# A change to a kernel

A Trainium2 kernel in raw Bass. Each change is traced through the code before it is run; then its result is given, and at the end why.

## The inputs

From the reference program:

~~~python
D_MODEL = 1024
BATCH = 1
SEQ = 256
DEPTH = 2
DEC_BATCH = 1
DEC_SEQ = 512
PAST_LEN = 128
N_MEM = 256
HY_WIDTH = 512
HY_CONV = 3
HY_EMB = 33
HY_BANDS = (HY_EMB - 1) // 2
HY_ORDER = 64
HY_DECAY_TARGET = 1e-2
HY_FAST_PCT = 0.3
HY_SLOW_PCT = 1.5
SSM_WIDTH = 512
SSM_HEAD_DIM = 64
SSM_HEADS = SSM_WIDTH // SSM_HEAD_DIM
SSM_GROUPS = 2
SSM_STATE = 128
SSM_CONV = 5
SSM_CHUNK = 128
BC_WIDTH = SSM_GROUPS * SSM_STATE
XBC_WIDTH = SSM_WIDTH + 2 * BC_WIDTH
MIX_WIDTH = HY_WIDTH + SSM_WIDTH
IN_WIDTH = 3 * HY_WIDTH + SSM_WIDTH + XBC_WIDTH + 2 * SSM_HEADS
XA_HEADS = 4
XA_HEAD_DIM = D_MODEL // XA_HEADS
D_FF = 4 * D_MODEL
EPS = 1e-5
kernel_name = "hyena_ssd_parallel_encoder"
f32 = jnp.float32
~~~

The reference program's inputs, by name, type and shape:

~~~text
x_prompt: float32 [1, 256, 1024]
x_sample: float32 [1, 512, 1024]
mem_prompt: float32 [1, 256, 1024]
mem_sample: float32 [1, 256, 1024]
norm_mix: float32 [2, 1024]
w_in: float32 [2, 1024, 3088]
hy_conv_w: float32 [2, 3, 1536]
hy_conv_b: float32 [2, 1536]
hy_fw1: float32 [2, 33, 64]
hy_fb1: float32 [2, 64]
hy_fw2: float32 [2, 64, 64]
hy_fb2: float32 [2, 64]
hy_fw3: float32 [2, 64, 1024]
hy_fb3: float32 [2, 1024]
hy_sin_freq: float32 [2, 64]
hy_bias: float32 [2, 512]
hy_norm: float32 [2, 512]
ssm_conv_w: float32 [2, 5, 1024]
ssm_conv_b: float32 [2, 1024]
ssm_dt_bias: float32 [2, 2, 8]
ssm_A_log: float32 [2, 2, 8]
ssm_D: float32 [2, 8]
ssm_norm: float32 [2, 512]
w_out: float32 [2, 1024, 1024]
norm_xattn: float32 [2, 1024]
norm_mem: float32 [2, 1024]
w_q: float32 [2, 1024, 1024]
w_kv: float32 [2, 1024, 2048]
w_o: float32 [2, 1024, 1024]
norm_mlp: float32 [2, 1024]
w_up: float32 [2, 1024, 4096]
w_down: float32 [2, 4096, 1024]
norm_final: float32 [1024]
~~~

## The kernel

This version passes the check below. Parts that the changes do not touch are left out, as marked.

~~~python
from contextlib import ExitStack
import numpy as np
import concourse.bass as bass
from concourse import mybir
F32 = mybir.dt.float32
F32R = mybir.dt.float32r
ALU = mybir.AluOpType
ACT = mybir.ActivationFunctionType
AX = mybir.AxisListType
P = 128
DEPTH = 2
D = 1024
KT = D // P
LP, LS = 256, 512
T = LP + LS
# ... lines 16 to 23 left out
XD = D // XH
QUARTERS = 4
EPS = 1e-5
NEG = -1e30
# ... lines 28 to 37 stand in the diff
PAR = {}
for _name, _n in (("g_next", 8), ("g_xa", 8), ("g_mem", 8), ("g_mlp", 8), ("hcw", 36), ("hcb", 12),
                  ("scw", 40), ("scb", 8), ("hbias", 4), ("hnorm", 4), ("snorm", 4), ("fb1", 1),
                  ("fb2", 1), ("freq", 1), ("dtb", 16), ("alog", 16), ("D", 8), ("fw1", 64), ("fw2", 64),
# ... lines 42 to 55 left out
_rest = TWO_PI
for _ in range(3):
    _m, _e = np.frexp(_rest)
    _part = float(np.ldexp(np.round(_m * 2 ** 9) / 2 ** 9, _e)) if len(PI_PARTS) < 2 else float(np.float32(_rest))
# ... lines 60 to 66 stand in the diff
    def link(self, ins):
        ins.then_inc(self.sem, 1)
        self.n += 1
        self.eng.wait_ge(self.sem, self.base + self.n)
def build_trunk(nc, xT, memT, wstream, dft, fw3, params, consts, yT):
    ctx = ExitStack()
    with ctx:
        def sem(name):
            return ctx.enter_context(nc.semaphore(name))
        BASE = 16512
        TB = 4 * KT * T
        oX, oA, oB = BASE, BASE + TB, BASE + 3 * TB
# ... lines 79 to 81 left out
        at = [oLO + 2 * 4096]
        def place(name, shape, off, dt=F32):
            return nc.alloc_sbuf_tensor_at(name, shape, dt, offset=off)
        def small(name, shape, dt=F32):
# ... lines 86 to 89 left out
            at[0] += (n + 31) // 32 * 32
            return t
        X = place("X", [P, KT, T], oX)
        A_hi, A_lo = place("A_hi", [P, KT, T], oA, F32R), place("A_lo", [P, KT, T], oA + TB, F32R)
        B_hi, B_lo = place("B_hi", [P, KT, T], oB, F32R), place("B_lo", [P, KT, T], oB + TB, F32R)
        raw = place("raw", [P, AHEAD, D], oRAW)
        whi, wlo = place("whi", [P, 2, D], oHI, F32R), place("wlo", [P, 2, D], oLO, F32R)
# ... lines 97 to 102 stand in the diff
        rmem_bc = small("rmem_bc", [P, M2])
        stat = small("stat", [P, 4, 8])
        rcol, rmem = small("rcol", [P, 8]), small("rmem", [P, 4])
# ... lines 106 to 108 left out
        oE = (at[0] + 255) // 256 * 256
# ... lines 110 to 123 left out
        wxh, wxl = place("wxh", [P, D], oRING, F32R), place("wxl", [P, D], oRING + 4096, F32R)
# ... lines 125 to 155 left out
        relu = [place(f"relu{i}", [P, T], oE + 3072 * i) for i in range(2)]
        hidf = [place(f"hidf{i}", [P, T], oE + 6144 + 3072 * i) for i in range(2)]
        outs = place("outs", [P, KT, T], oB)
        mem_sq, mem_acc = rbc[:, 0:M2], rmem_bc[:, :]
        x_sq = place("x_sq", [P, KT, T], oB)
        q_sample = place("q_sample", [P, 4, LS // 2], oE)
# ... lines 162 to 167 stand in the diff
            return (hpa, hpb)[t in (1, 4, 5)][:, (2, 2, 0, 1, 0, 1)[t], part, :]
        def sp_(tile, part):
            return (spa, spb)[tile in (2, 3, 5)][:, (0, 1, 0, 1, 2, 2)[tile], part, :]
        xa, xb, xm = (A_hi, A_lo), (B_hi, B_lo), (m_hi, m_lo)
        G = [ctx.enter_context(nc.psum_tensor(f"G{i}", [P, 1024], F32)) for i in range(2)]
        M = [ctx.enter_context(nc.psum_tensor(f"M{i}", [P, 1024], F32)) for i in range(2)]
        PS, OUT_BANKS = (G[0], G[1], M[0]), (0, 1, 2, 1, 0, 1, 0, 1)
        MB = [M[0][:, 0:512], M[0][:, 512:1024], M[1][:, 0:512], M[1][:, 512:1024]]
        GB = [G[0][:, 0:512], G[0][:, 512:1024], G[1][:, 0:512], G[1][:, 512:1024]]
# ... lines 177 to 179 left out
        def par_(name, i=0, n=1, rows=P):
            o = PAR[name] + i
            return par[0:rows, o:o + n]
# ... lines 183 to 186 left out
        raw_in = [sem(f"raw_in{i}") for i in range(AHEAD)]
# ... lines 188 to 190 left out
        hi_done, neg_done, chunk_used = sem("hi_done"), sem("neg_done"), sem("chunk_used")
        half_used = sem("half_used")
        lo_in = [[sem(f"lo_in{s}_{h}") for h in range(2)] for s in range(2)]
        lo_first = sem("first_low_parts")
        psum_free = sem("psum_free")
# ... lines 196 to 198 left out
        xg_mix, xg_att, xg_mlp = sem("xg_mix"), sem("xg_att"), sem("xg_mlp")
# ... lines 200 to 225 left out
        m_hid, m_lod = sem("mem_hi_done"), sem("mem_lo_done")
        v_ev = sem("v_evacuated")
        sc_mm, sc_max, p_exp, p_nrm, p_t, p_tc, o_mm, o_hi, o_lo = (sem(n) for n in (
# ... lines 229 to 234 stand in the diff
        def gate_bank(t):
            return GB[t] if t < 4 else MB[t - 2]
        def tr_bank(i):
            return (GB[0], GB[1], MB[3])[i]
# ... lines 239 to 255 left out
        def _(sp):
# ... lines 257 to 259 left out
            for k in range(KT):
                sp.dma_start(X[:, k, :], xT[k * P:(k + 1) * P, :]).then_inc(x_in[k], 16)
            sp.dma_start(raw[:, 1, :], wstream[1]).then_inc(raw_in[1], 16)
            sp.dma_start(cst[:, 0:g0], consts[:, 0:g0]).then_inc(s_cst, 16)
            sp.dma_start(cst[:, g0 + KT:], consts[:, g0 + KT:]).then_inc(s_cst, 16)
            sp.dma_start(par[:, :], params[0]).then_inc(s_par, 16)
            sp.wait_ge(lo_first, 4)
# ... lines 267 to 276 stand in the diff
                sp.dma_start(fw3_fwd, fw3[L][0:66, 0:HY]).then_inc(fw3_in, 16)
# ... lines 278 to 290 stand in the diff
                        sp.wait_ge(off_add, L * 8 + 8)
                    elif u in (N_FWD, N_FWD + 1, N_FWD + 3):
                        sp.wait_ge(fk_mm, L * 12 + (2, 4, None, 8)[u - N_FWD])
                    elif u == N_FWD + 2:
                        sp.wait_ge(fw_mm, L * 6 + 2)
                    sp.dma_start(ring[:, n % 2, :], dft[n]).then_inc(ring_in[n % 2], 16)
                    if n == N_FWD + 3:
                        sp.wait_ge(ys_t, L * TT + TT)
                        for i in range(3):
                            sp.dma_start(itab[:, i, :], dft[N_INV + i]).then_inc(itab_in, 16)
# ... lines 301 to 313 stand in the diff
                sp.wait_ge(out_r, k + 1)
                sp.dma_start(yT[k * P:(k + 1) * P, :], outs[:, k, :]).then_inc(out_done, 16)
# ... lines 316 to 328 stand in the diff
                for h in range(2):
                    part = slice(h * 512, (h + 1) * 512)
                    act.wait_ge((half_used, chunk_used)[h], c + 1)
                    act.activation(wlo[:, s, part], raw[:, s, part], ACT.Copy, scale=-1.0).then_inc(neg_done, 1)
# ... lines 333 to 339 stand in the diff
                if not square_first:
                    act.activation(dst_hi[:, m, :], X[:, m, :], ACT.Copy, scale=gain).then_inc(g_hi, 1)
                act.wait_ge(acc_step, sq_n + 1)
                act.activation(sq[:, 0:T], X[:, m, :], ACT.Square).then_inc(sq_done, 1)
                if square_first:
                    act.activation(dst_hi[:, m, :], X[:, m, :], ACT.Copy, scale=gain).then_inc(g_hi, 1)
# ... lines 346 to 350 left out
            def first_chunk(s):
                act.wait_ge(raw_in[s], 16)
                for h in range(2):
                    part = slice(h * 512, (h + 1) * 512)
                    act.activation(whi[:, s, part], raw[:, s, part], ACT.Copy).then_inc(hi_done, 1)
            first_chunk(0)
            act.wait_ge(s_gain, 16)
            for m in range(KT):
                act.wait_ge(x_in[m], 16)
                act.activation(A_hi[:, m, :], X[:, m, :], ACT.Copy, scale=c_("g_first", m, m + 1)).then_inc(g_hi, 1)
# ... lines 361 to 367 stand in the diff
                act.activation(negA[:, :], par_("alog", 0, 16), ACT.Exp).then_inc(wdt_h, 1)
                for j in range(20):
                    high_part(L, C_IN + j)
                    if j == 8:
                        act.wait_ge(cum_t, L + 1)
                        act.activation(cumT[:, :, :], MB[2][:, 128:384].rearrange("p (d l) -> p d l", d=2),
                                       ACT.Copy).then_inc(cum_hi, 1)
# ... lines 375 to 435 left out
                def copy_odd(n, dst, banks):
                    half = dst.shape[2]
# ... lines 438 to 487 left out
                act.activation(acc[0:1, 0:HY], GB[2][0:1, :], ACT.Copy).then_inc(nyq, 1)
                act.activation(acc[32:33, 0:HY], GB[3][0:1, :], ACT.Copy).then_inc(nyq, 1)
                act.wait_ge(ys_c, L * TT + TT)
                for j in range(4):
                    act.activation(A_hi[:, j, :], ysf[:, j, :], ACT.Copy, scale=par_("snorm", j)).then_inc(ys_hi, 1)
# ... lines 493 to 499 stand in the diff
                    act.wait_ge(lo_in[0][h], L * (CH * 8) + C_OUT * 8)
                    act.activation(wxl[:, part], raw[:, 0, part], ACT.Copy, scale=-1.0).then_inc(neg_done, 1)
                    act.activation(wxh[:, part], raw[:, 0, part], ACT.Copy).then_inc(hi_done, 1)
# ... lines 503 to 522 left out
                for m in range(16):
                    high_part(L, C_V0 + m)
                    if m in (3, 15):
# ... lines 526 to 529 left out
                        for t in range(4):
                            act.activation(vt[:, t, h * 512:(h + 1) * 512], MB[t], ACT.Copy,
                                           scale=rmem[:, t:t + 1]).then_inc(v_ev, 1)
                def exps(h):
                    for i in range(3):
# ... lines 535 to 537 left out
                        for t in (2 * i, 2 * i + 1):
                            act.activation(prob[h % 2][:, t, :], sc_bank(t), ACT.Exp, bias=stat[:, 2, t:t + 1],
                                           scale=1.0 / 16.0, accum_out=stat[:, 3, t:t + 1]).then_inc(p_exp, 1)
# ... lines 541 to 547 left out
                for h in range(XH):
                    for i in range(3):
# ... lines 550 to 552 left out
                        act.activation(probT[h % 2][:, :, i * 256:(i + 1) * 256],
                                       tr_bank(i).rearrange("p (k t) -> p k t", k=2), ACT.Copy).then_inc(p_tc, 1)
                    if h + 1 < XH:
                        exps(h + 1)
                    for i in range(2):
                        act.wait_ge(o_mm, L * 8 + (2 * h + i + 1))
                        act.activation(B_hi[:, 2 * h + i, :], G[i][:, 256:1024], ACT.Copy).then_inc(o_hi, 1)
# ... lines 560 to 593 stand in the diff
            t, g = n // 2, n % 2
            tk = slice(t * P, (t + 1) * P)
            if n:
                pe.wait_ge(cb_c, L * 12 + n)
# ... lines 598 to 630 left out
        def _(pe):
            mm, turn = pe.matmul, pe.transpose
# ... lines 633 to 642 left out
            def tile(c, slot, t, tp, src, ready=None, hook=None, cols=SEGS, ks=(0, KT), hook_at=None, aside=False):
                if ks[0] == 0:
                    pe.wait_ge(psum_free, t + 1)
                for k in range(*ks):
                    if k in (0, 4):
# ... lines 648 to 654 stand in the diff
                        w_hi, w_lo = (w[:, k * P:(k + 1) * P] for w in (wxh, wxl))
                    for w, parts in ((w_hi, src), (w_lo, src[:1])):
                        for a, b in cols:
                            out = PS[tp][:, 256 + a:256 + b] if len(cols) == 2 else PS[tp][:, 512:1024]
                            for p in parts:
                                last = mm(out, w, p[:, k, a:b], start=(k == 0 and w is w_hi and p is parts[0]),
                                          stop=(k == KT - 1 and w is w_lo))
                    if k == 3:
                        last.then_inc(half_used, 1)
                if ks[1] == KT:
                    last.then_inc(chunk_used, 1)
# ... lines 666 to 675 left out
            for L in range(DEPTH):
                def project(j, ready=None, hook=None, hook_at=None):
                    tile(L * CH + j, j % 2, L * TILES + j, j % 2, xa, ready, hook, hook_at=hook_at)
                def hidden(i):
                    if i == 1:
                        pe.wait_ge(s_par, L * 16 + 16)
                        pe.wait_ge(ring_in[0], ring_value(L, N_FEAT))
                        pe.wait_ge(st_rbc, L * 4 + 1)
                        wgt, src_ = par_("fw1", 0, P, 33), ring[0:33, 0, :]
                    else:
                        pe.wait_ge(f_sin, L * 2 + 1)
                        wgt, src_ = par_("fw2", 0, P, 64), acc[0:64, :]
                    for a, b in SEGS:
                        last = mm(M[1][:, 256 + a:256 + b], wgt, src_[:, a:b], start=True, stop=True)
                    last.then_inc(f_mm, 1)
# ... lines 691 to 1013 left out
                with pe.Fori(1, KT // 2) as i:
                    for s in range(2):
                        tile(L * CH + i * 2 + (C_O + s), s, L * TILES + i * 2 + (T_O + s), s, xb)
                def up(c, t, first):
                    for m in range(8):
                        hook = (lambda: stat_bcast(L * NORMS + 5, rcol)) if first and m == 1 else None
                        tile(c + m, m % 2, t + m, m % 2, xa, (xg_mlp, L * KT) if first and m == 0 else None, hook)
# ... lines 1021 to 1034 stand in the diff
            last.then_inc(st_sum, 1)
        @block.vector
        def _(dve):
            ch = Chain(dve, v_step)
            link = ch.link
            tt, ts, stt = dve.tensor_tensor, dve.tensor_scalar, dve.scalar_tensor_tensor
            def f(ap):
                return ap.bitcast(F32)
# ... lines 1043 to 1064 left out
            def residual(c, t, tp, m, dst=None, gain=None, ready=None, n_hi=None, n_sq=None, square_first=False):
                dve.wait_ge(chunk_used, c + 1)
                dve.wait_ge(psum_free, t + 2)
                tt(X[:, m, :], X[:, m, :], PS[tp][:, 256:1024], ALU.add).then_inc(psum_free, 1)
                if dst is None:
                    return
                dve.wait_ge(psum_free, t + 3)
                if square_first:
                    add_square(n_sq, m)
                dve.wait_ge(g_hi, n_hi + 1)
                stt(out=dst[1][:, m, :], in0=X[:, m, :], scalar=gain, in1=f(dst[0][:, m, :]),
                    op0=ALU.mult, op1=ALU.subtract).then_inc(ready, 1)
                if not square_first:
# ... lines 1078 to 1083 stand in the diff
                    part = slice(h * 512, (h + 1) * 512)
                    dve.wait_ge(hi_done, 2 * s + h + 1)
                    tt(wlo[:, s, part], raw[:, s, part], f(whi[:, s, part]), ALU.subtract).then_inc(lo_first, 1)
            first_low(0)
# ... lines 1088 to 1092 left out
            for m in range(1, KT):
                dve.wait_ge(pre_sq, m + 1)
                ins = tt(acc[:, 0:T], x_sq[:, 0, :] if m == 1 else acc[:, 0:T], x_sq[:, m, :], ALU.add)
                if m < KT - 1:
                    link(ins)
                else:
# ... lines 1099 to 1107 stand in the diff
                for i in range(2):
                    link(dve.memset(pad[i][:, 0:2], 0.0))
                    link(dve.memset(pad[i][:, 2 + LP:4 + LP], 0.0))
                    link(dve.memset(pad[i][:, 4 + T:6 + T], 0.0))
                def conv(j, i, taps, w, bias, dst, unpadded=None):
                    dve.wait_ge(chunk_used, L * CH + (j + 1))
# ... lines 1114 to 1117 left out
                    n, first = T + 2, 2 - taps // 2
# ... lines 1119 to 1245 left out
                def pair(a, b):
                    link(tt(a, a, b, ALU.add))
                    return stt(out=b, in0=b, scalar=-2.0, in1=a, op0=ALU.mult, op1=ALU.add)
# ... lines 1249 to 1340 left out
                def hyena(a, b, banks, odd, n):
                    half = (b - a) // 2
# ... lines 1343 to 1423 left out
                for m in range(KT):
                    residual(L * CH + (C_O + m), L * TILES + (T_O + m), m % 2, m, xa, par_("g_mlp", m), xg_mlp,
                             L * 24 + (16 + m), L * 24 + (8 + m))
                def mlp_up(c, t, h):
                    for m in range(8):
                        dve.wait_ge(chunk_used, c + (m + 1))
                        stt(out=relu[m % 2][:, :], in0=G[m % 2][:, 256:1024], scalar=0.0, in1=rbc[:, :],
# ... lines 1431 to 1452 stand in the diff
            dve.wait_ge(s_par, DEPTH * 16 + 16)
            for k in range(KT):
                stt(out=outs[:, k, :], in0=X[:, k, :], scalar=par_("g_next", k), in1=rbc[:, :],
# ... lines 1456 to 1461 left out
def weight_stream(i):
    out = []
    for n in range(DEPTH):
        w_in, w_kv, up, down = i["w_in"][n], i["w_kv"][n], i["w_up"][n], i["w_down"][n]
# ... lines 1466 to 1505 left out
def constants(i):
# ... lines 1507 to 1514 left out
    row = np.arange(P) % 64
# ... lines 1516 to 1528 left out
def dft_stream():
    chunks = np.zeros((DFT, P, D), np.float32)
# ... lines 1531 to 1533 left out
    for length, t0 in ((LP, 0), (LS, 2)):
# ... lines 1535 to 1540 left out
        chunks[N_FEAT, 65, start] = 1
        start += length
        low, high = np.log(1e-2) / 1.5, np.log(1e-2) / 0.3
# ... lines 1544 to 1550 left out
    for length in (LS, LP):
        nt, half = length // P, length // 2
# ... lines 1553 to 1616 left out
~~~

## The check

Each version is built for the chip and then run in the instruction-level simulator with its race detector on. The run must end, and the outputs must be finite and agree with the reference within bounds. A version can fail by a data race, a semaphore race, a deadlock, NaN or inf, wrong values, a read of memory that it has not written, or a refusal by the build. The simulator fills memory that was never written with NaN and refuses most reads of bytes that still belong to an earlier tile.

## Change 1, to the kernel above

~~~diff
--- before.py
+++ after.py
@@ -28,10 +28,14 @@
 SEQS = ((0, 2), (2, 6))
 SEGS = ((0, LP), (LP, T))
 C_IN, C_GATE, C_OUT, C_V0, C_K, C_V1, C_Q, C_O, C_MLP = 0, 20, 24, 32, 36, 44, 48, 56, 64
-CH = C_MLP + 16 * QUARTERS
+STREAM = C_MLP + 16 * QUARTERS
+FAST = QUARTERS - 1
+CH = STREAM - 8 * FAST
+LOADS = CH // 2 + 2 * FAST
 AHEAD = 2
 T_IN, T_OUT, T_K, T_Q, T_O, T_MLP = 0, 20, 28, 36, 44, 52
-TILES = T_MLP + 64
+TILES = T_MLP + 64 - 8 * FAST
+HALF_T = T // 2
 N_FEAT, N_WIN, N_FWD, N_INV = 0, 1, 4, 10
 DFT = N_INV + 3
 _off = 0
@@ -60,7 +64,6 @@
     PI_PARTS.append(_part)
     _rest -= _part
 ROUND = 1.5 * 2 ** 23
-V_LAYER = 286
 class Chain:
     def __init__(self, eng, sem):
         self.eng, self.sem, self.base, self.n = eng, sem, 0, 0
@@ -97,6 +100,7 @@
         cst = small("cst", [P, NCONST])
         par = small("par", [P, NPAR])
         wdt2 = small("wdt2", [P, KT, 2, 16], F32R)
+        o_rbc = at[0]
         rbc = small("rbc", [P, T])
         acc = small("acc", [P, T + 6])
         sq = small("sq", [P, T + 6])
@@ -162,6 +166,28 @@
         q_prompt = place("q_prompt", [P, 4, LP // 2], oE + 4096)
         itab = place("itab", [P, 3, D], oB + 24576)
         yf = place("yf", [P, 4, T], oB + 36864)
+        def combo(i):
+            o = oA + 12288 * i if i < 4 else oE + 12288 * (i - 4)
+            return tuple(place(f"mlp_{n}{i}", [P, 4, HALF_T], o + 6144 * j, F32R) for j, n in enumerate(("hi", "lo")))
+        B11, B21, B22, T1, T2, T3, T4 = combos = [combo(i) for i in range(7)]
+        x_hat = [place(f"x_hat{i}", [P, T], oE + 36864 + 3072 * i) for i in range(2)]
+        t_one, t_two, t_three, t_four = acc[:, 0:HALF_T], acc[:, HALF_T:T], sq[:, 0:HALF_T], sq[:, HALF_T:T]
+        raw_b = place("raw_b", [P, 2, D], oE + 36864)
+        assert oE + 36864 + 8192 <= 229344
+        p_one, p_five, v_sum = acc[:, 0:HALF_T], acc[:, HALF_T:T], sq[:, 0:HALF_T]
+        w_low = place("w_low", [P, 512], o_rbc, F32R)
+        h_buf = [sq[:, HALF_T:T], rmem_bc[:, 0:HALF_T]]
+        def pair_raw(p):
+            return (raw, raw_b)[p % 2]
+        def quad(p, row, col):
+            return pair_raw(p)[:, row, col * 512:(col + 1) * 512]
+        def part_of(j):
+            return j % 4 // 2, slice(j % 2 * 512, j % 2 * 512 + 512)
+        def stream(L, c):
+            if c < C_MLP + 16:
+                return L * STREAM + c
+            q, m = divmod(c - C_MLP - 16, 8)
+            return L * STREAM + C_MLP + 16 * (q + 1) + 8 + m
         def q_at(j):
             return qfa[:, j, :] if j < 5 else qfb[:, j - 5, :]
         def hp(t, part):
@@ -229,6 +255,13 @@
             "scores", "score_max", "prob_exp", "prob_ready", "prob_turned", "prob_copied", "o_product", "o_hi", "o_ready"))
         h_sq, h_hi, h_lo = sem("hidden_square"), sem("hidden_hi"), sem("hidden_ready")
         out_r = sem("out_ready")
+        c_src, c_hi, c_lo = sem("combination_ready"), sem("combination_hi"), sem("combination_lo")
+        raw_b_in = [sem(f"raw_b_in{i}") for i in range(2)]
+        u_mm, u_hi, u_neg, u_neg1, u_dlo = (sem(n) for n in ("fast_product", "fast_hi", "fast_neg", "fast_first_neg", "fast_lo"))
+        u_lo = [sem(f"fast_low_in{i}") for i in range(3)]
+        u_s = sem("weight_sums")
+        u_p1, u_p5, u_v, u_u1, u_c = sem("p1_copied"), sem("p5_copied"), sem("p5_p7_added"), sem("p1_p6_added"), sem("fast_sum")
+        u_c11, u_sq, u_h, u_hh, u_hl = (sem(n) for n in ("c11_relu", "c11_square", "fast_hidden", "fast_hidden_hi", "fast_hidden_lo"))
         NORMS = 5
         def sc_bank(t):
             return MB[t // 2][:, (t % 2) * 256:(t % 2) * 256 + 256]
@@ -267,10 +300,10 @@
             def chunks(L, first, number):
                 with sp.Fori(0, number // AHEAD) as i:
                     for s in range(AHEAD):
-                        c = L * CH + i * AHEAD + (first + s)
-                        sp.wait_ge(hi_done, c * 2 + 2)
-                        sp.dma_start(raw[:, s, :], wstream[c + AHEAD]).then_inc(raw_in[s], 16)
-            with sp.Fori(0, DEPTH) as L:
+                        c = i * AHEAD + (first + s)
+                        sp.wait_ge(hi_done, c * 2 + (L * CH * 2 + 2))
+                        sp.dma_start(raw[:, s, :], wstream[c + (L * STREAM + AHEAD)]).then_inc(raw_in[s], 16)
+            for L in range(DEPTH):
                 sp.dma_start(ring[0:33, 0, 0:T], dft[N_FEAT][0:33, 0:T]).then_inc(ring_in[0], 16)
                 chunks(L, 0, C_GATE + 2)
                 sp.wait_ge(psum_free, L * TILES + 20 + 2)
@@ -278,13 +311,13 @@
                 sp.dma_start(fw3_bwd, fw3[L][0:66, HY:D]).then_inc(fw3_in, 16)
                 sp.dma_start(acc[64:66, 0:T], dft[N_FEAT][64:66, 0:T]).then_inc(fw3_in, 16)
                 for k in range(2):
-                    c = L * CH + C_GATE + 2 + k
+                    c, w = L * CH + C_GATE + 2 + k, L * STREAM + C_GATE + 2 + k
                     if k == 1:
                         sp.wait_ge(chunk_used, L * CH + (C_GATE + 2))
                         for n in range(3):
                             sp.dma_start(win[:, n, :], dft[N_WIN + n]).then_inc(win_in, 16)
                     sp.wait_ge(hi_done, c * 2 + 2)
-                    sp.dma_start(raw[:, k, :], wstream[c + AHEAD]).then_inc(raw_in[k], 16)
+                    sp.dma_start(raw[:, k, :], wstream[w + AHEAD]).then_inc(raw_in[k], 16)
                 for n in range(N_FWD, N_INV):
                     u = n - 2
                     if n == N_FWD:
@@ -301,13 +334,34 @@
                 for k in range(KT):
                     c = L * CH + C_OUT + k
                     sp.wait_ge(hi_done, c * 2 + 2)
-                    sp.dma_start(raw[:, k % AHEAD, :], wstream[c + AHEAD]).then_inc(raw_in[k % AHEAD], 16)
+                    sp.dma_start(raw[:, k % AHEAD, :], wstream[L * STREAM + C_OUT + k + AHEAD]).then_inc(raw_in[k % AHEAD], 16)
                     if k < 2:
                         sp.wait_ge(fw_mm, L * 6 + 6)
                     else:
                         sp.wait_ge(m_lod, L * KT + k - 1)
                     sp.dma_start(mraw[:, k % 2, :], memT[k * P:(k + 1) * P, :]).then_inc(mem_in[k % 2], 16)
-                chunks(L, C_V0, CH - C_V0)
+                chunks(L, C_V0, C_MLP + 16 - C_V0)
+                for q in range(1, QUARTERS):
+                    U, w = (L * FAST + q - 1) * 4, L * STREAM + C_MLP + 16 * q
+                    def pair(p, buf, arrived):
+                        for row in range(2):
+                            if p > 1:
+                                sp.wait_ge(u_dlo, 4 * (U + p - 2) + 4)
+                                sp.wait_ge(u_neg, 2 * (U + p - 2) + 1 + row)
+                            sp.dma_start(buf[:, row, :], wstream[w + 2 * p + row]).then_inc(arrived[row], 16)
+                    if q == 1:
+                        sp.wait_ge(c_lo, 28 * (L + 1))
+                    else:
+                        sp.wait_ge(u_dlo, 4 * U)
+                        sp.wait_ge(u_neg, 2 * U)
+                    pair(1, raw_b, raw_b_in)
+                    pair(2, raw, raw_in)
+                    pair(3, raw_b, raw_b_in)
+                    pair(4, raw, raw_in)
+                    for m in range(8):
+                        c = L * CH + C_MLP + 8 + 8 * q + m
+                        sp.wait_ge(hi_done, c * 2 + 2)
+                        sp.dma_start(raw[:, m % 2, :], wstream[w + 8 + m + AHEAD]).then_inc(raw_in[m % 2], 16)
                 sp.wait_ge(xg_mix, L * KT + 2 * KT)
                 sp.dma_start(par[:, :], params[L + 1]).then_inc(s_par, 16)
             for k in range(KT):
@@ -316,13 +370,34 @@
             sp.wait_ge(out_done, KT * 16)
         @block.gpsimd
         def _(pool):
-            for c in range(AHEAD, DEPTH * CH):
+            def low_halves(L, c):
                 for h in range(2):
                     part = slice(h * 512, (h + 1) * 512)
-                    pool.wait_ge(neg_done, 2 * (c - AHEAD) + h + 1)
-                    low = wxl[:, part] if c % CH == C_OUT + 2 else wlo[:, c % 2, part]
-                    pool.dma_start(low, wstream[c][:, part],
+                    pool.wait_ge(neg_done, 2 * (L * CH + c - AHEAD) + h + 1)
+                    low = wxl[:, part] if c == C_OUT + 2 else wlo[:, c % 2, part]
+                    pool.dma_start(low, wstream[stream(L, c)][:, part],
                                    accum_op=ALU.add).then_inc(lo_in[c % 2][h], 16)
+            for L in range(DEPTH):
+                for c in range(0 if L else AHEAD, C_MLP + 16):
+                    low_halves(L, c)
+                for q in range(1, QUARTERS):
+                    U, w = (L * FAST + q - 1) * 4, L * STREAM + C_MLP + 16 * q
+                    def first_low(p):
+                        pool.wait_ge(u_neg1, U + p + 1)
+                        pool.dma_start(w_low[:, :], wstream[w + 2 * p][:, 0:512], accum_op=ALU.add).then_inc(u_lo[0], 16)
+                    def later_low(p, i):
+                        s, part = part_of(7 * p + (4, 6)[i])
+                        pool.wait_ge(u_neg, 2 * (U + p) + i + 1)
+                        pool.dma_start(wlo[:, s, part], wstream[w + 2 * p + i][:, 512:1024],
+                                       accum_op=ALU.add).then_inc(u_lo[1 + i], 16)
+                    first_low(0)
+                    for p in range(4):
+                        later_low(p, 0)
+                        if p < 3:
+                            first_low(p + 1)
+                        later_low(p, 1)
+                    for m in range(8):
+                        low_halves(L, C_MLP + 8 + 8 * q + m)
         @block.scalar
         def _(act):
             def split(s, c):
@@ -333,7 +408,7 @@
                     act.activation(whi[:, s, part], raw[:, s, part], ACT.Copy).then_inc(hi_done, 1)
             def high_part(L, c):
                 s = (c + 2) % AHEAD
-                act.wait_ge(raw_in[s], L * (CH // AHEAD * 16) + 16 * ((c + 2) // AHEAD + 1))
+                act.wait_ge(raw_in[s], 16 * (L * LOADS + (c + 2) // AHEAD + 1))
                 split(s, L * CH + c)
             def gained(m, ready, dst_hi, gain, sq_n, square_first=False):
                 act.wait_ge(*ready)
@@ -361,7 +436,7 @@
             first_chunk(1)
             for m in range(KT):
                 act.activation(x_sq[:, m, :], X[:, m, :], ACT.Square).then_inc(pre_sq, 1)
-            with act.Fori(0, DEPTH) as L:
+            for L in range(DEPTH):
                 act.wait_ge(s_par, L * 16 + 16)
                 act.activation(wdt2[:, :, 0, :], par_("wdt", 0, 128).rearrange("p (k c) -> p k c", k=KT),
                                ACT.Copy).then_inc(wdt_h, 1)
@@ -493,7 +568,7 @@
                 for j in range(2, 6):
                     for part in range(2):
                         copy_k(j, part)
-                act.wait_ge(raw_in[0], L * (CH // AHEAD * 16) + 16 * ((C_OUT + 2) // AHEAD + 1))
+                act.wait_ge(raw_in[0], 16 * (L * LOADS + (C_OUT + 2) // AHEAD + 1))
                 act.wait_ge(fw_mm, L * 6 + 6)
                 for h in range(2):
                     part = slice(h * 512, (h + 1) * 512)
@@ -560,34 +635,100 @@
                 for m in range(KT):
                     high_part(L, C_O + m)
                     gained(m, (psum_free, L * TILES + (T_O + m + 3)), A_hi, par_("g_mlp", m), L * 24 + (8 + m))
-                def mlp_up(Lq, Lt, Lh, q0):
+                def first_up():
                     for m in range(8):
-                        s = (m + 2) % AHEAD
-                        act.wait_ge(raw_in[s], Lq * (16 // AHEAD) + 16 * ((m + 2) // AHEAD + 1))
-                        split(s, Lq + m)
-                        if q0 and m == 0:
+                        high_part(L, C_MLP + m)
+                        if m == 0:
                             std(L * NORMS + 5, TT, True)
-                        act.wait_ge(psum_free, Lt + (m + 3))
+                        act.wait_ge(psum_free, L * TILES + T_MLP + m + 3)
                         act.activation(hidf[m % 2][:, :], relu[m % 2][:, :], ACT.Square).then_inc(h_sq, 1)
-                        act.wait_ge(h_sq, Lh + (m + 1))
+                        act.wait_ge(h_sq, L * 8 + (m + 1))
                         act.activation(B_hi[:, m, :], hidf[m % 2][:, :], ACT.Copy).then_inc(h_hi, 1)
-                def mlp_down(Lq, last):
+                def combine(g):
+                    n = (L * 4 + g) * 6
+                    for i, (src, ready) in enumerate(((x_hat[0][:, 0:HALF_T], 1), (x_hat[1][:, 0:HALF_T], 2), (x_hat[1][:, HALF_T:T], 2),
+                                                      (t_one, 3), (t_two, 4), (t_three, 5), (t_four, 6))):
+                        act.wait_ge(c_src, n + ready)
+                        act.activation(combos[i][0][:, g, :], src, ACT.Copy).then_inc(c_hi, 1)
+                def arrival(q, p):
+                    if p % 2 == 0:
+                        return raw_in, L * LOADS + (C_MLP + 16) // 2 + 6 * (q - 1) + p // 2
+                    return raw_b_in, (L * FAST + q - 1) * 2 + p // 2
+                def first_neg(q, p):
+                    arrived, k = arrival(q, p)
+                    act.wait_ge(arrived[0], 16 * (k + 1))
+                    act.activation(w_low[:, :], quad(p, 0, 0), ACT.Copy, scale=-1.0).then_inc(u_neg1, 1)
+                def weight_high(q, j):
+                    U, (p, n) = (L * FAST + q - 1) * 4, divmod(j, 7)
+                    s, part = part_of(j)
+                    arrived, k = arrival(q, p)
+                    U += p
+                    if n == 6:
+                        act.wait_ge(arrived[1], 16 * (k + 1))
+                    if n in (1, 2, 3, 5):
+                        act.wait_ge(u_s, 4 * U + (2, 1, 3, None, 4)[n - 1])
+                    src = quad(p, *((0, 0), (1, 0), (0, 0), (0, 0), (0, 1), (0, 0), (1, 1))[n])
+                    if n in (4, 6):
+                        act.activation(wlo[:, s, part], src, ACT.Copy, scale=-1.0).then_inc(u_neg, 1)
+                    act.activation(whi[:, s, part], src, ACT.Copy).then_inc(u_hi, 1)
+                def fast_up(q):
+                    U0 = (L * FAST + q - 1) * 4
+                    for i in range(28):
+                        U, n = U0 + i // 7, i % 7
+                        bank = (GB, MB)[i // 7 % 2]
+                        act.wait_ge(u_mm, 7 * U0 + i + 1)
+                        if i < 24:
+                            weight_high(q, i + 4)
+                        else:
+                            s, part = part_of(i)
+                            if i % 2 == 0:
+                                act.wait_ge(raw_in[s], 16 * (L * LOADS + (C_MLP + 16) // 2 + 6 * (q - 1) + 2 + 1))
+                            act.activation(wlo[:, s, part], raw[:, s, part], ACT.Copy, scale=-1.0).then_inc(neg_done, 1)
+                            act.activation(whi[:, s, part], raw[:, s, part], ACT.Copy).then_inc(hi_done, 1)
+                        if n == 1 and i < 21:
+                            first_neg(q, i // 7 + 1)
+                        if n == 0:
+                            act.wait_ge(u_c, 3 * U + 1)
+                            act.activation(p_one, bank[0][:, 0:HALF_T], ACT.Copy).then_inc(u_p1, 1)
+                        if n == 1:
+                            act.activation(p_five, bank[2][:, 0:HALF_T], ACT.Copy).then_inc(u_p5, 1)
+                        if n == 4:
+                            act.activation(h_buf[1], bank[0][:, 0:HALF_T], ACT.Relu).then_inc(u_c11, 1)
+                            act.wait_ge(u_c11, U + 1)
+                            act.activation(h_buf[1], h_buf[1], ACT.Square).then_inc(u_sq, 1)
+                            act.wait_ge(u_sq, U + 1)
+                        if n >= 3:
+                            k, half, buf, ready = ((1, 1, 0, 1), (0, 0, 1, None), (0, 1, 0, 2), (1, 0, 1, 3))[n - 3]
+                            if ready is not None:
+                                act.wait_ge(u_h, 3 * U + ready)
+                            act.activation(B_hi[:, 2 * (i // 7) + k, half * HALF_T:(half + 1) * HALF_T], h_buf[buf],
+                                           ACT.Copy).then_inc(u_hh, 1)
+                def mlp_down(q):
+                    c = L * CH + C_MLP + 8 + 8 * q
                     for m in range(8):
-                        s = (m + 10) % AHEAD
+                        s = m % 2
+                        last = q == QUARTERS - 1
+                        if q == 0 and m < 4:
+                            combine(m)
                         if last and m == 7:
-                            gained(m, (psum_free, L * TILES + (T_MLP + 56 + m + 3)), A_hi, par_("g_next", m), L * 24 + (16 + m), True)
-                        act.wait_ge(raw_in[s], Lq * (16 // AHEAD) + 16 * ((m + 10) // AHEAD + 1))
-                        split(s, Lq + (m + 8))
+                            gained(m, (psum_free, L * TILES + (TILES - 8 + m + 3)), A_hi, par_("g_next", m), L * 24 + (16 + m), True)
+                        if m < 6 or last:
+                            first = (C_MLP + 8) // 2 if q == 0 else (C_MLP + 16) // 2 + 6 * (q - 1) + 2
+                            act.wait_ge(raw_in[s], 16 * (L * LOADS + first + (m + 2) // 2 + 1))
+                            split(s, c + m)
+                        else:
+                            if m == 6:
+                                first_neg(q + 1, 0)
+                            for h in range(2):
+                                act.wait_ge((half_used, chunk_used)[h], c + m + 1)
+                                weight_high(q + 1, 2 * s + h)
                         if last and m < 7:
-                            gained(m, (psum_free, L * TILES + (T_MLP + 56 + m + 3)), A_hi, par_("g_next", m), L * 24 + (16 + m))
-                mlp_up(L * CH + C_MLP, L * TILES + T_MLP, L * 32, True)
-                mlp_down(L * CH + C_MLP, False)
-                with act.Fori(1, QUARTERS - 1) as q:
-                    Lq = L * CH + q * 16 + C_MLP
-                    mlp_up(Lq, L * TILES + q * 16 + T_MLP, L * 32 + q * 8, False)
-                    mlp_down(Lq, False)
-                mlp_up(L * CH + (C_MLP + 48), L * TILES + (T_MLP + 48), L * 32 + 24, False)
-                mlp_down(L * CH + (C_MLP + 48), True)
+                            gained(m, (psum_free, L * TILES + (TILES - 8 + m + 3)), A_hi, par_("g_next", m), L * 24 + (16 + m))
+                first_up()
+                mlp_down(0)
+                for q in range(1, QUARTERS):
+                    fast_up(q)
+                    mlp_down(q)
             act.wait_ge(st_sum, DEPTH * NORMS + 1)
             act.activation(rbc[:, :], M[1][:, 256:1024], ACT.Sqrt, scale=1.0 / D, bias=c_("eps", 0, 1)).then_inc(st_std, 1)
         def blocks(pe, L, n):
@@ -648,7 +789,9 @@
                         half_in(c, slot, k // 4)
                     if hook is not None and k in (hook_at or (4,)):
                         hook()
-                    if ready is not None:
+                    if ready is not None and ready[0] is u_hl:
+                        pe.wait_ge(u_hl, ready[1] + k // 2 * 4 + 3 + k % 2)
+                    elif ready is not None:
                         pe.wait_ge(ready[0], ready[1] + (k + 1))
                     w_hi, w_lo = (w[:, slot, k * P:(k + 1) * P] for w in (whi, wlo))
                     if aside:
@@ -1021,14 +1164,46 @@
                         if first and m == 0:
                             pe.wait_ge(acc_step, L * 24 + 17)
                             stat_sum()
-                def down(c, t, h):
+                def down(q):
                     for m in range(8):
-                        tile(c + (8 + m), m % 2, t + (8 + m), m % 2, xb, (h_lo, h) if m == 0 else None)
+                        tile(L * CH + C_MLP + 8 + 8 * q + m, m % 2, L * TILES + T_MLP + 8 + 8 * q + m, m % 2, xb,
+                             ((h_lo, L * 8) if q == 0 else (u_hl, 16 * (L * FAST + q - 1))) if m == 0 else None)
+                def fast_up(q):
+                    U0 = (L * FAST + q - 1) * 4
+                    for p in range(4):
+                        U, bank = U0 + p, (GB, MB)[p % 2]
+                        for n, (src, b) in enumerate(((B11, 0), (T1, 2), (T3, 3), (T2, 1), (B21, 0), (B22, 2), (T4, 3))):
+                            j = 7 * p + n
+                            s, part = part_of(j)
+                            if p == 0 and n == 0:
+                                pe.wait_ge(psum_free, L * TILES + T_MLP + 16 + 8 * (q - 1) + 2)
+                                pe.wait_ge(c_lo, 28 * (L + 1))
+                            if p >= 2 and n < 4:
+                                pe.wait_ge(*((u_c11, U - 1), (u_c, 3 * U - 3), (u_c, 3 * U - 2), (u_u1, U - 1))[n])
+                            if n >= 4:
+                                pe.wait_ge((u_p1, u_p5, u_v)[n - 4], U + 1)
+                            pe.wait_ge(u_hi, 7 * U0 + j + 1)
+                            if n in (0, 4, 6):
+                                pe.wait_ge(u_lo[n // 3], 16 * (U + 1))
+                            else:
+                                pe.wait_ge(u_dlo, 4 * U + (1, 2, 3, None, 4)[n - 1])
+                            out = bank[b][:, 0:HALF_T]
+                            for k in range(4):
+                                w = part.start + k * P
+                                w_hi, w_lo = whi[:, s, w:w + P], wlo[:, s, w:w + P]
+                                if n == 0:
+                                    w_lo = w_low[:, k * P:(k + 1) * P]
+                                mm(out, w_hi, src[0][:, k, :], start=(n < 4 and k == 0), stop=False, skip_group_check=n > 3)
+                                mm(out, w_hi, src[1][:, k, :], start=False, stop=False, skip_group_check=n > 3)
+                                last = mm(out, w_lo, src[0][:, k, :], start=False, stop=(k == 3), skip_group_check=n > 3)
+                            last.then_inc(u_mm, 1)
+                    pe.wait_ge(u_c11, U0 + 3)
+                    pe.wait_ge(u_c, 3 * U0 + 10)
                 up(L * CH + C_MLP, L * TILES + T_MLP, True)
-                down(L * CH + C_MLP, L * TILES + T_MLP, L * 32)
+                down(0)
                 for q in range(1, QUARTERS):
-                    up(L * CH + (q * 16 + C_MLP), L * TILES + (q * 16 + T_MLP), False)
-                    down(L * CH + (q * 16 + C_MLP), L * TILES + (q * 16 + T_MLP), L * 32 + q * 8)
+                    fast_up(q)
+                    down(q)
             pe.wait_ge(acc_step, DEPTH * 24 + 1)
             for a, b in SEGS:
                 last = mm(M[1][:, 256 + a:256 + b], c_("ones"), acc[:, a:b], start=True, stop=True)
@@ -1078,6 +1253,7 @@
                     add_square(n_sq, m)
             dve.memset(stat[:, 0, :], 0.0).then_inc(psum_free, 1)
             dve.memset(stat[:, 1, :], 0.0).then_inc(psum_free, 1)
+            dve.memset(stat[:, 2, :], 0.0).then_inc(u_c, 1)
             dve.wait_ge(psum_free, 2)
             def first_low(s):
                 for h in range(2):
@@ -1099,9 +1275,7 @@
                     ins.then_inc(acc_step, 1)
                     dve.wait_ge(acc_step, 1)
             dve.wait_ge(s_cst, 32)
-            start = ch.n
-            with dve.Fori(0, DEPTH) as L:
-                ch.base = L * V_LAYER
+            for L in range(DEPTH):
                 dve.wait_ge(wdt_h, L * 2 + 2)
                 tt(wdt2[:, :, 1, :], par_("wdt", 0, 128).rearrange("p (k c) -> p k c", k=KT), f(wdt2[:, :, 0, :]),
                    ALU.subtract).then_inc(wdt_l, 1)
@@ -1431,22 +1605,107 @@
                             op0=ALU.max, op1=ALU.mult).then_inc(psum_free, 1)
                         dve.wait_ge(h_hi, h + (m + 1))
                         tt(B_lo[:, m, :], hidf[m % 2][:, :], f(B_hi[:, m, :]), ALU.subtract).then_inc(h_lo, 1)
-                def mlp_down(c, t, last=False):
+                def combine(g):
+                    n, k = (L * 4 + g) * 6, (L * 4 + g) * 7
+                    if k:
+                        dve.wait_ge(c_lo, k)
+                    for i in range(2):
+                        stt(out=x_hat[i][:, :], in0=X[:, g + 4 * i, :], scalar=par_("g_mlp", g + 4 * i), in1=rbc[:, :],
+                            op0=ALU.mult, op1=ALU.mult).then_inc(c_src, 1)
+                    b11, b12, b21, b22 = (x_hat[i][:, j * HALF_T:(j + 1) * HALF_T] for i in range(2) for j in range(2))
+                    dve.wait_ge(c_src, n + 2)
+                    tt(t_one, b12, b11, ALU.subtract).then_inc(c_src, 1)
+                    dve.wait_ge(c_src, n + 3)
+                    tt(t_two, b22, t_one, ALU.subtract).then_inc(c_src, 1)
+                    tt(t_three, b22, b12, ALU.subtract).then_inc(c_src, 1)
+                    dve.wait_ge(c_src, n + 4)
+                    tt(t_four, b21, t_two, ALU.subtract).then_inc(c_src, 1)
+                    for i, src in enumerate((b11, b21, b22, t_one, t_two, t_three, t_four)):
+                        dve.wait_ge(c_hi, k + i + 1)
+                        tt(combos[i][1][:, g, :], src, f(combos[i][0][:, g, :]), ALU.subtract).then_inc(c_lo, 1)
+                def weight_low(q, j):
+                    U, (p, n) = (L * FAST + q - 1) * 4, divmod(j, 7)
+                    s, part = part_of(j)
+                    a11, a12, a21, a22 = (quad(p, i, k) for i in range(2) for k in range(2))
+                    if n == 1:
+                        arrived, k = (raw_in, L * LOADS + (C_MLP + 16) // 2 + 6 * (q - 1) + p // 2) if p % 2 == 0 else \
+                            (raw_b_in, (L * FAST + q - 1) * 2 + p // 2)
+                        dve.wait_ge(u_neg1, U + p + 1)
+                        dve.wait_ge(u_hi, 7 * (U + p) + 1)
+                        dve.wait_ge(arrived[1], 16 * (k + 1))
+                        tt(a11, a11, a21, ALU.subtract).then_inc(u_s, 1)
+                        dve.wait_ge(u_s, 4 * (U + p) + 1)
+                        tt(a21, a21, a22, ALU.add).then_inc(u_s, 1)
+                    if n in (1, 2, 3, 5):
+                        dve.wait_ge(u_hi, 7 * U + j + 1)
+                        src = a21 if n == 1 else a11
+                        tt(wlo[:, s, part], src, f(whi[:, s, part]), ALU.subtract).then_inc(u_dlo, 1)
+                    if n == 2:
+                        dve.wait_ge(u_dlo, 4 * (U + p) + 2)
+                        tt(a11, a22, a11, ALU.subtract).then_inc(u_s, 1)
+                    if n == 4:
+                        dve.wait_ge(u_dlo, 4 * (U + p) + 3)
+                        tt(a11, a12, a11, ALU.subtract).then_inc(u_s, 1)
+                def fast_up(q):
+                    U0 = (L * FAST + q - 1) * 4
+                    for i in range(28):
+                        U, n = U0 + i // 7, i % 7
+                        bank = (GB, MB)[i // 7 % 2]
+                        def hidden(h):
+                            dve.wait_ge(u_c, 3 * U + h + 1)
+                            buf = h_buf[h // 3]
+                            stt(out=buf, in0=buf, scalar=0.0, in1=buf, op0=ALU.max, op1=ALU.mult).then_inc(u_h, 1)
+                        def hidden_low(k, half, buf, order):
+                            dve.wait_ge(u_hh, 4 * U + order + 1)
+                            where = (slice(None), 2 * (i // 7) + k, slice(half * HALF_T, (half + 1) * HALF_T))
+                            tt(B_lo[where], h_buf[buf], f(B_hi[where]), ALU.subtract).then_inc(u_hl, 1)
+                        if n in (2, 3, 5, 6):
+                            dve.wait_ge(u_mm, 7 * U0 + i + 1)
+                        if n == 2:
+                            dve.wait_ge(u_p5, U + 1)
+                            tt(v_sum, p_five, bank[3][:, 0:HALF_T], ALU.add).then_inc(u_v, 1)
+                        if n == 3:
+                            tt(p_one, p_one, bank[1][:, 0:HALF_T], ALU.add).then_inc(u_u1, 1)
+                            dve.wait_ge(u_u1, U + 1)
+                            if U:
+                                dve.wait_ge(u_hl, 4 * U - 1)
+                            tt(h_buf[0], p_one, v_sum, ALU.add).then_inc(u_c, 1)
+                            hidden(1)
+                        if n == 5:
+                            dve.wait_ge(u_hl, 4 * U + 1)
+                            tt(h_buf[0], p_one, bank[2][:, 0:HALF_T], ALU.add).then_inc(u_c, 1)
+                            hidden(2)
+                        if n == 6:
+                            dve.wait_ge(u_hl, 4 * U + 2)
+                            tt(h_buf[1], p_one, bank[3][:, 0:HALF_T], ALU.add).then_inc(u_c, 1)
+                            hidden(3)
+                        if i < 24:
+                            weight_low(q, i + 4)
+                        if n >= 3:
+                            hidden_low(*((1, 1, 0, 0), (0, 0, 1, 1), (0, 1, 0, 2), (1, 0, 1, 3))[n - 3])
+                def mlp_down(q):
+                    c, t = L * CH + C_MLP + 8 + 8 * q, L * TILES + T_MLP + 8 + 8 * q
                     for m in range(8):
-                        if last:
-                            residual(c + (8 + m), t + (8 + m), m % 2, m, xa, par_("g_next", m), xg_mix,
+                        if q == 0 and m < 4:
+                            combine(m)
+                        if q < QUARTERS - 1 and m == 6:
+                            weight_low(q + 1, 0)
+                        if q < QUARTERS - 1 and m == 7:
+                            weight_low(q + 1, 1)
+                            weight_low(q + 1, 2)
+                        if q == QUARTERS - 1:
+                            residual(c + m, t + m, m % 2, m, xa, par_("g_next", m), xg_mix,
                                      L * 24 + (24 + m), L * 24 + (16 + m), m == 7)
                         else:
-                            residual(c + (8 + m), t + (8 + m), m % 2, m)
+                            residual(c + m, t + m, m % 2, m)
+                    if q < QUARTERS - 1:
+                        weight_low(q + 1, 3)
                 statistics(L * NORMS + 5, L * 4 + 4)
-                mlp_up(L * CH + C_MLP, L * TILES + T_MLP, L * 32)
-                mlp_down(L * CH + C_MLP, L * TILES + T_MLP)
-                with dve.Fori(1, QUARTERS - 1) as q:
-                    mlp_up(L * CH + q * 16 + C_MLP, L * TILES + q * 16 + T_MLP, L * 32 + q * 8)
-                    mlp_down(L * CH + q * 16 + C_MLP, L * TILES + q * 16 + T_MLP)
-                mlp_up(L * CH + (C_MLP + 48), L * TILES + (T_MLP + 48), L * 32 + 24)
-                mlp_down(L * CH + (C_MLP + 48), L * TILES + (T_MLP + 48), True)
-            assert ch.n - start == V_LAYER, ("V_LAYER", ch.n - start)
+                mlp_up(L * CH + C_MLP, L * TILES + T_MLP, L * 8)
+                mlp_down(0)
+                for q in range(1, QUARTERS):
+                    fast_up(q)
+                    mlp_down(q)
             dve.wait_ge(st_std, DEPTH * NORMS + 1)
             dve.reciprocal(rbc[:, :], rbc[:, :]).then_inc(st_rc, 1)
             dve.wait_ge(st_rc, DEPTH * NORMS + 1)
~~~

### Trace

1. Hunks in order.
 - Constants: `STREAM` = 64+64 = 128, `FAST` = 3, `CH` = 128-24 = 104, `LOADS` = 52+6 = 58, `TILES` = 52+64-24 = 92, `HALF_T` = 384. `V_LAYER` goes.
 - Placements: `o_rbc`, seven `combos`, `x_hat`, `raw_b`, `w_low` over `rbc`, `h_buf` in `sq` and `rmem_bc`, `p_one`/`p_five` in `acc`, `v_sum` in `sq`.
 - Semaphores: c_*, u_*, raw_b_in.
 - SP: the layer loop is unrolled; `chunks` and new pair loads into `raw`/`raw_b`.
 - Pool: `low_halves`, `first_low`, `later_low`.
 - Scalar: `high_part` count, `combine`, `first_neg`, `weight_high`, `fast_up`, `mlp_down`.
 - Tensor: `ready` for u_hl, `down(q)`, `fast_up` with seven products in GB/MB.
 - Vector: memset to `u_c`, `combine`, `weight_low`, `fast_up`, `mlp_down`.

2. Space and overlap. A combo is 2 x 4x384x4 = 12288 bytes per partition. Four from oA end at oA+49152 = 2·TB (TB = 4·8·768 = 24576), so they fill A_hi and A_lo exactly, ending at oB. Three from oE fill 36864, `x_hat` fills 6144, and `raw_b` 8192 at oE+36864. The assert bounds the end by 229344 = 224 KiB - 32 bytes. `raw_b` overlays `x_hat`; SP waits for `c_lo` 28·(L+1) before pair 1, i.e. all combinations of the layer. Does combine in `down(0)` overwrite A while `up` reads it? combine(0) precedes the residual of m=0 on Vector; `mlp_up` there has waited `chunk_used` through up's m=7, so all reads of `xa` are complete before Vector's first `c_src`, and Scalar waits for `c_src`. Regions at oE: `hidf` and `relu` end at oE+12288, exactly combo 4 (B22? B11,B21,B22,T1 are 0..3; T2 is 4). combine(0) writes T2 over `relu0..1`,`hidf`: Vector's last use of `hidf` waits `h_hi`, before its combine(0); the Scalar write of T2 waits c_src n+4, later. Closed.

3. Is X still the normalised input when combined? `combine(m)` for m<4 reads X rows m and m+4, with `rbc`. Vector order is combine(0), residual(0), combine(1), residual(1)... Residual m alters X row m only. combine(1) reads rows 1 and 5, untouched so far; combine(3) reads 3 and 7 before residual(3). Good. Within Vector, the residual add to row m follows combine's reads; combine's last wait on c_hi shows c_src was complete. `rbc` normalisation: `up` applies `rbc` after relu for the first quarter, once in relu times rbc; the formula x·g·rbc is the same by positivity. `w_low` overlays `rbc` and is written by first_neg(1,0) at m=6 of `mlp_down(0)` on Scalar. Scalar has finished combine(3), whose c_hi waits follow c_src n+2, after all `rbc` reads. Good. `rbc` has 3072 bytes; w_low needs 2048.

4. The product algebra. B = [[b11,b12],[b21,b22]]: rows are k halves (X g, g+4), columns token halves. T1=b12-b11, T2=b22-T1, T3=b22-b12, T4=b21-T2. Weights: n=1 uses a21+a22 (S1); a11 first becomes a11-a21 (S3), then after n=2's high/low a11 = a22-S3... the order must be checked. n=1 `weight_low`: a11←a11-a21, a21←a21+a22. n=1 weight is quad(1,0)=S1·T1. n=2 is a11-a21 times T3. n=2 tail: a11 = a22-(a11-a21) = a21+a22-a11 = S2. n=3 is S2 times T2. n=4 is quad(0,1)=a12 times B21. n=4 tail: a11 = a12-S2 = S4. n=5 is S4·B22. n=6 is a22·T4. These are Winograd's seven with the orientation A·B: a11b11, a12b21, S4b22, a22T4 (sign: T4 here = b21-T2, so added), S1T1, S2T2, S3T3.
 C11 = P1+P2: bank 0 takes n=0 then accumulates n=4. U2 = P1+P6: p_one. C12 = U2+P5+P3: n=5 accumulates in bank 2 on P5 (S1T1), and C12 = p_one + bank2. C21 = U2+P7+(a22·T4): bank 3 accumulates P7 with n=6. C22 = U2+P7+P5 = p_one+v_sum. All agree. The S2 sign: standard S2=S1-A11 and T2=B22-T1. Good. Is quad(p,row,col) of rows = output halves and columns = k halves? The stream layout in `weight_stream` is left out; B_hi index 2p+k holds output row k, n=3 gives C22 as k=1, half 1, matching.

5. PSUM. GB[i] and MB[i] are whole 2 KiB banks. n=0..3 use banks 0,2,3,1, each with start at k=0. Second groups have start False and add onto set bits in banks 0, 2, 3. Are those banks clear of other starts between? Bank 0's n=4 waits `u_p1`, so the read of P1 is before. n=5 waits `u_p5`, n=6 waits `u_v`. The stop at n<4 with later continued writes uses skip_group_check. `start=False` for k>0. Bits remain set over cols 0..383. Good.
 Does a reader race with a writer of a bank? P1 read by Scalar in bank 0 at n=0, after u_mm; the writer n=4 waits for u_p1. Bank 3 read by Vector into v_sum after u_mm of n=2; n=6 waits u_v. Bank 1 read after n=3; next writer is pair p+2 n=3, waits u_u1 ≥ U-1 = U(p-2)+1. Good. Bank 0 of p+2 waits u_c11 U-1: C11 Relu of U-2 is its U-2+1-th. But `u_c11` is increased only by the first Relu; good. Bank 2: `u_c` 3U-3 = 3(U-2)+3: with the memset's initial 1, sums C22, C12, C21 give 3(U-2)+2,3,4. n=5's C12 makes 3(U-2)+3. Bank 3 3U-2 = 3(U-2)+4. Good.
 Quarter end: pe waits u_c11 U0+3 and u_c 3U0+10. Pairs 0-2 done (u_c = 1+3(U0+3) = 3U0+10). Pair 3 uses MB. `down` tiles use PS[m%2] = G0, G1: GB. Pair 2 used GB and is drained by these. Next quarter's fast_up pair 0 uses GB, waits psum_free for the last `down` tile: t values T_MLP+16+8(q-1)+2, i.e. count of residuals through T_MLP+15: base 2+68. Good. Pair 1 uses MB, last drained by pair 3 of the previous quarter: h_lo through u_hl waited in `down`, which includes C21 of pair 3 (16 per quarter). Good. For q=1 MB: pre-existing stats in M[0] and M[1]; the stat readers finished before `rbc`. Good.

6. psum_free counts: tile waits t+1; `down(q)` t base T_MLP+8+8q: q=0 60..67, q=1 68..75, q=3 84..91. TILES=92. Consistent. chunk_used: fast products do not increment it; c base CH index C_MLP+8+8q: 72.., to 96..103; CH=104. half_used similar.

7. Raw load counts. Per layer raw slot: c+2 for c up to C_MLP+15: prologue gives layer-0 slots 0,1 once. chunks runs to load wstream C_MLP+17, i.e. pairs 1 row 0 and 1 (p=0) into raw. Loads per slot: 1 prologue +(80/2=40). `arrival(q=1,p=0)` index 40, wait 16·41. Good. Then pair 2 index 41 and `arrival` with p=2 gives +1. Pair 4 = w+8,w+9 which are the first two down chunks: index 42; Scalar waits `...+2+1` = 43 loads. Good. Then eight down loads add four: 47, last being the next quarter's first pair: q=2 p=0 index 46 → 47. Matches. Per quarter 6. Layer total 40+18=58=LOADS. The last quarter's last two load the next layer's wstream 0,1: w+8+7+2 = C_MLP+48+17 = 129 = STREAM+1. Good. For the last layer this needs wstream rows 256 and 257; the old code likewise read c+AHEAD up to 257, so the table holds them.
 high_part in layer 1: 16(58+1+c//2...) with c=0: (0+2)//2+1=2: 16·(LOADS+2)?

8. Correct that reading: `high_part` for c=0 waits for load index 1 + 1 = 2 loads. So c=0 in slot 0 needs two loads; two prologue loads then exist per slot? Chunk 0's `first_chunk(0)` handles stream 0 and 1 early; so `high_part(L,c)` splits chunk c+2's data, with `split(s, L*CH+c)` waiting chunk c to be used first. Thus high_part runs two ahead. chunks(0): waits hi_done c·2+2, loads c+2. So raw load index for chunk x is x//2. In `first_up` high_part(C_MLP+m) for m=0..7 splits C_MLP+2..C_MLP+9, and `mlp_down(0)` m<6 splits C_MLP+10..15 with wait index first=(72)//2=36, +(m+2)//2+1: m=0 → 38 loads, chunk 74//2=37 → 38. Good. m=6,7 weigh the first four fast halves, waiting half_used/chunk_used. For fast i≥24 the down chunks w+8,w+9 are split, with raw index 42 → 43. `mlp_down(q)` m=0 wants w+10: first=40+6(q-1)+2=42, +1+1 = 44. Good. hi_done: before this, count at chunk c of CH numbering: prologue 4, layer through C_MLP+15 gives 160, each quarter 16. Down wait c·2+2 with c=C_MLP+8+8q+m=80+m at q=1: 162: the split of chunk 80 in fast i=24,25. Good.

9. Reuse of raw and raw_b. pair(2, raw) rows wait p>1: u_dlo 4(U+p-2)+4 = 4U+4 and u_neg 2U+1+row. Pair index p-2 = 0. Row 0: quad(0,0) last read by n=5 subtract, quad(0,1) by n=4 neg, n=4 high and n=5's combo. Row 0's a12 `whi` copy by Scalar of n=4 (after neg) must be complete: u_neg 2U+1 is the neg, not the high. u_dlo 4 comes after u_hi 7U+5+1 waited by Vector, which counts Scalar's n=5 high, after n=4's. Row 1: n=6 on a22: neg is u_neg 2U+2, but the `whi` copy of n=6 comes after the neg in Scalar order:
 `act.activation(wlo[...], src, Copy, scale=-1.0).then_inc(u_neg, 1)`
 `act.activation(whi[...], src, Copy).then_inc(u_hi, 1)`.
 SP waits only u_neg 2U+2 for row 1, then `sp.dma_start(buf[:, 1, :], ...)`. That DMA may overwrite a22 while the `whi` copy still reads it. Is there some other order? u_dlo 4U+4 concerns n=5, before n=6. Nothing waits for u_hi j=6. So the write of row 1 and the read by the n=6 `whi` copy have no order.

10. Does the same pattern exist in row 0? It closes by u_hi as shown. Row 1 of pair(3, raw_b), pair(4, raw): same hole. And for q>1's `pair(1, raw_b)` the waits u_dlo 4U and u_neg 2U, where the previous quarter's last n=6 high again follows; but SP previously waited hi_done of that quarter's down chunks (after it in Scalar order, counted on completion), so that one closes. Older chunk loads wait `hi_done`, which is the second of the pair of reads or is it? In `split` the neg comes first and then `whi`→hi_done, so hi_done covers both. The new wait uses the first of two.

11. Could another wait cover it? wlo's low DMA on Pool likewise waits u_neg but touches only wlo and DRAM. SP's program: pair(2) row 1 waits u_dlo, u_neg only; prior SP waits are older. Scalar issues neg and then high on one strict FIFO with no wait between; the high reads about 512 elements, while the DMA is released upon neg's completion. Timing leaves DMA roughly 2 µs late, so values are likely right, yet the race detector works on order, not time.

12. Remaining places. `h_buf[1]` Relu and in-place Square: waits u_c11, u_sq; Vector's C12 goes to h_buf[0], waits u_hl 4U+1 (hidden_low of C22, buf 0). C21 into h_buf[1] waits u_hl 4U+2 (C11 low). C11 Relu of the next pair writing h_buf[1] while the previous pair's C21 low reads it: Scalar's n=4 Relu follows its n=0 wait u_c 3U+1 only, but mm n=6... Scalar at n=3 waits u_h 3U+1, where the Vector had waited u_hl 4U-1 only, the C12 low; the C21 low is the 4U-th, earlier on Vector's queue in issue; Vector's n=3 `u_hl 4U-1` does not cover it. But weight_low's later u_dlo and u_s do not state its completion either; Vector's completions in order are a FIFO matter. A second weaker suspicion.

13. Forecast. Algebra, banks and counts close; what remains is the overwrite of row 1 of `raw`/`raw_b` against the n=6 `whi` copy, unordered on every schedule, met first at q=1, pair(2). A data race is the expected failure, with the h_buf[1] reuse behind it.

Verdict before the run: it fails with a data race (chance of passing: 21 in 100).

### Result

The version failed with a data race.

~~~text
RaceCondition: Single-core race (core 0)
WRITE(raw_54) without proper synchronization with prior op READ(raw_54) which is Activation instruction #709, but this WRITE is only synchronized with Activation instructions through #708. The current op is SDMA packets on HWDGE queue of SP (qSPDynamicHW) engines 0,1,2,3,4,5,6,7,8,9,10,11,12,13,14,15 (#121 on engine 0).
Prior Instruction I-2881 : ACT Activation out=[dt.float32r@whi_55_set+1024:[[2048, 128], [1, 512]]] in=[dt.float32@raw_54_set+1536:[[2048, 128], [1, 512]], 0, 1, 0] func=ActivationFunctionType.Copy  update:S[fast_hi]++1
Current Instruction I-314 :  SP DMACopy wait:S[fast_neg]>=2 out=[dt.float32@raw_54_set+1024:[[2048, 128], [1, 1024]]] in=[dt.float32@wstream_set+11141120:[[1024, 128], [1, 1024]]] queue=qSPDynamicHW mode=Copy oob_is_err=True cce_op=AluOpType.bypass single_packet=False ant_dge_precooked=True  update:S[raw_in1]+=16
~~~

## Trying a fix

Step 9 found it. Activation #708 is pair 0's second `u_neg`, counted by `S[fast_neg]>=2`; #709 is the following `u_hi` copy, still reading `a22` at `raw_54_set+1536`. The SP load I-314 needs `u_hi` 7. Both `u_neg` waits become `u_hi` waits, although `hi_done` already closes the later one.

~~~diff
--- before.py
+++ after.py
@@ -348,5 +348,5 @@
                             if p > 1:
                                 sp.wait_ge(u_dlo, 4 * (U + p - 2) + 4)
-                                sp.wait_ge(u_neg, 2 * (U + p - 2) + 1 + row)
+                                sp.wait_ge(u_hi, 7 * (U + p - 2) + 5 + 2 * row)
                             sp.dma_start(buf[:, row, :], wstream[w + 2 * p + row]).then_inc(arrived[row], 16)
                     if q == 1:
@@ -354,5 +354,5 @@
                     else:
                         sp.wait_ge(u_dlo, 4 * U)
-                        sp.wait_ge(u_neg, 2 * U)
+                        sp.wait_ge(u_hi, 7 * U)
                     pair(1, raw_b, raw_b_in)
                     pair(2, raw, raw_in)
~~~

`u_hi` rises seven times per pair; 5 and 7 mark the last Scalar reads of rows 0 and 1, each after its negation. The awaited copies need only loads that SP has already issued, so no deadlock should arise. The `h_buf[1]` suspicion of step 12 looks closed by a wait on a later Vector instruction. Left-out lines and a hidden second race remain the risk, but passing is more likely than not. Chance of passing: 77 in 100.

The patched version passed the check.

The run confirms the new waits, and the patch cures the fault; it was not run on a chip. In the forecast, "5 and 7 mark the last Scalar reads of rows 0 and 1" is false for row 0: product n = 5 also reads `quad(p, 0, 0)` and raises `u_hi` 6. The kept `u_dlo` wait covers that read. For the same reason the new `u_hi` wait adds nothing for row 0; the row 1 wait is the one that cures. The second hunk is redundant by `hi_done`. Neither was tested alone.

## Why change 1 failed

A refill must be ordered after every earlier read of the bytes that it overwrites; the message reports one such write and the read before it. A semaphore raised by an earlier read from the same buffer does not count the later one.

Before the change, SP's chunk loads waited on `hi_done`, which `split` raises with the second of its two copies.

A chip has the same gap: the DMA may overwrite a weight still being copied. The Trainium skill's DMA page gives about 0.6 µs to first byte, and its ScalarE page puts a 512-element copy near 0.61 µs; harm is possible, not run.

The trace in hindsight. The forecast was right, by the real cause. Step 9 decided it, and step 10 rightly extends it to pairs 3 and 4.

Step 3, "whose c_hi waits": Scalar's `combine` waits on `c_src` and raises `c_hi`; the `c_hi` waits are Vector's. The conclusion stands.

Step 8, "`first_chunk(0)` handles stream 0 and 1 early": `first_chunk(s)` splits slot s only; `first_chunk(1)` does the other.

Step 9, "Nothing waits for `u_hi` j=6": the Tensor engine does, with `pe.wait_ge(u_hi, 7 * U0 + j + 1)`; it is SP's chain of waits that does not reach it.

Step 11, "DMA roughly 2 µs late": that is the whole fixed cost, mostly completion; the HWDGE first byte is about 0.6 µs, so "values are likely right" lacks support.

Step 12, "its n=0 wait u_c 3U+1 only": Scalar also waits `u_mm` at each trip, `u_s` in `weight_high` and, as the step itself goes on to say, `u_h` 3U+1 at n = 3. Vector issues that `u_h` increment after the previous C21 low part, so the wait for it covers that part too, which the step overlooks. So "do not state its completion either" is wrong as well: the `u_s` increment of n = 4, for which Scalar waits before its n = 5 copy, is also issued after that low part. The patched version keeps these lines, so the check accepts them.

Step 4 rests on the left-out `weight_stream`.

To carry over. When a buffer is refilled, list the reads of the bytes that each load overwrites, row by row where rows are loaded separately. Check that the load's waits reach the last read on each engine, by counting it or a later compute instruction of that engine, or through another engine's wait, as `u_dlo` does here for row 0.
